# A change to a kernel

A Trainium2 kernel in raw Bass. Each change is traced through the code before it is run; then its result is given, and at the end why.

## The inputs

From the reference program:

~~~python
D_MODEL = 1024
BATCH = 1
SEQ = 1024
DEPTH = 2
DEC_BATCH = 8
DEC_SEQ = 1
PAST_LEN = 4096
PAGE_SIZE = 128
HEAD_DIM = 64
A_WIDTH = D_MODEL // 2
CONV_W = 3
B_HEADS = (D_MODEL // 2) // HEAD_DIM
B_KV_HEADS = 2
SWA_WINDOW = 128
C_WIDTH = D_MODEL // 2
POOL_WINDOWS = (2, 4, 8, 16)
POOL_GROUPS = len(POOL_WINDOWS)
POOL_GC = C_WIDTH // POOL_GROUPS
POOL_PAD = max(POOL_WINDOWS) - 1
D_HEADS = (D_MODEL // 2) // HEAD_DIM
DIL_PATTERNS = ((128, 1), (512, 4), (2048, 16))
DIL_MAX_WINDOW = max(w for w, _ in DIL_PATTERNS)
MEM_LEN = 256
CA_HEADS = 4
CA_HEAD_DIM = D_MODEL // CA_HEADS
FFN_HIDDEN = -(-8 * D_MODEL // (3 * 256)) * 256
N_EVEN = (DEPTH + 1) // 2
N_ODD = DEPTH // 2
EVEN_IN = 3 * A_WIDTH + (B_HEADS + 2 * B_KV_HEADS) * HEAD_DIM
EVEN_SPLITS = (A_WIDTH, 2 * A_WIDTH, 3 * A_WIDTH, 3 * A_WIDTH + B_HEADS * HEAD_DIM,
               3 * A_WIDTH + (B_HEADS + B_KV_HEADS) * HEAD_DIM)
EVEN_MIX = A_WIDTH + B_HEADS * HEAD_DIM
RMS_EPS = 1e-6
~~~

The reference program's inputs, by name, type and shape:

~~~text
x_prompt: float32 [1, 1024, 1024]
x_sample: float32 [8, 1, 1024]
mem_prompt: float32 [1, 256, 1024]
cache_conv: float32 [1, 8, 2, 512]
cache_swa_k: float32 [1, 8, 128, 2, 64]
cache_swa_v: float32 [1, 8, 128, 2, 64]
state_pool: float32 [1, 8, 15, 512]
cache_dil_k: float32 [1, 8, 2048, 8, 64]
cache_dil_v: float32 [1, 8, 2048, 8, 64]
cache_mem_k: float32 [2, 8, 256, 4, 256]
cache_mem_v: float32 [2, 8, 256, 4, 256]
norm_mix: float32 [2, 1024]
norm_ca: float32 [2, 1024]
norm_mem: float32 [2, 1024]
norm_ffn: float32 [2, 1024]
norm_final: float32 [1024]
w_in_even: float32 [1, 1024, 2304]
conv_w: float32 [1, 3, 512]
sinks: float32 [1, 8]
w_out_even: float32 [1, 1024, 1024]
w_in_odd: float32 [1, 1024, 2048]
pool_w: float32 [1, 4, 128, 128]
pool_scale: float32 [1, 512]
w_out_odd: float32 [1, 1024, 1024]
w_ca_q: float32 [2, 1024, 1024]
w_ca_kv: float32 [2, 1024, 2048]
w_ca_o: float32 [2, 1024, 1024]
w_ffn_in: float32 [2, 1024, 5632]
w_ffn_out: float32 [2, 2816, 1024]
~~~

## The kernel

This version passes the check below. Parts that the changes do not touch are left out, as marked.

~~~python
from contextlib import ExitStack
import numpy as np
import concourse.bass as bass
from concourse import mybir
F32 = mybir.dt.float32
F32R = mybir.dt.float32r
ALU = mybir.AluOpType
ACT = mybir.ActivationFunctionType
AX_X = mybir.AxisListType.X
P = 128
D = 1024
SEQ = 1024
BATCH_S = 8
TOK = SEQ + BATCH_S
CH = D // P
TILE = TOK // 3
TILES = [(0, TILE), (TILE, 2 * TILE), (2 * TILE, TOK)]
MEM = 256
FFN = 2816
FFN_STEPS = FFN // 256
HEAD = 64
# ... lines 22 to 30 left out
GAINS = ["mix0", "mix1", "ca0", "ca1", "mem0", "mem1", "ffn0", "ffn1", "final"]
# ... lines 32 to 36 left out
RING = {"swa": 3, "dil": 2, "mem": 2}
def tile_plan(name):
    three = lambda who: [(b, who) for b in range(3)]
    if name == "kv0":
        return three("dve") * 2
    if name == "att0":
        return [(b, "dve") for b in (0, 1)] * 6
    if name.startswith("out") or name.startswith("caout"):
        return three("dve") * 2
    if name.startswith("cross"):
        return [(b, "dve") for b in (0, 1, 2, 0, 1, 2, 0, 1, 2, 0)]
    if name.startswith("ffnpre"):
        return three("dve")
    if name.startswith("ffnend"):
        return three("dve") * 11
    if name.startswith("ffn"):
        return three("dve") * 12
    if name == "pool1":
        return three("dve") * 4
    if name == "att1":
        return three("dve") * 6
    return []
# ... lines 59 to 98 left out
            events |= {"tile_done": len(plan), "freed_dve": len(plan)}
# ... lines 100 to 107 left out
def at(event, phase, turn=0, k=0):
    base = CREDIT.get(event, 0)
    for name, turns, _, events in PHASES:
        per = events.get(event, 0)
        if name == phase:
            return turn * per + (base + k)
        base += turns * per
    raise KeyError(phase)
def chunk_ready(source):
    def value(t, k):
        if source.startswith("into_mix0"):
            return at("lo_ready", source, 0, CH * t + k + 1)
        if source.startswith("into"):
            return at("lo_ready", source, 0, 12 * (k // 4) + 4 * t + 4) if k % 4 == 0 else None
        if "out" in source:
            return at("lo_ready", source, 3, 3 + t + 1) if k == 0 else None
        return at("lo_ready", source, 0, 4 * t + k // 2 + 1) if k % 2 == 0 else None
    return value
# ... lines 126 to 128 left out
    before = [j for j in range(p - 1, -1, -1) if plan[j][0] == bank]
# ... lines 130 to 176 left out
def slot_value(layer, crossing, turn, part=0):
    base, per = (0, 1) if layer == 0 else (8, 1) if crossing else (4, 2)
    return turn * (16 * per) + 16 * (base + part + 1)
def stored_before(layer, crossing, turn, part=0):
# ... lines 181 to 191 left out
def program(nc, dram):
    ctx = ExitStack()
    with ctx:
# ... lines 195 to 204 left out
        h_hi = place("h_hi", [P, CH, TOK], F32R)
        h_lo = place("h_lo", [P, CH, TOK], F32R)
# ... lines 207 to 210 left out
        gains = place("gains", [P, len(GAINS), CH])
# ... lines 212 to 221 left out
        places = {}
        def over(*items, start=None):
            at_, out = start or region, []
            for name, shape, dt in items:
                places[name] = at_
                out.append(place(name, shape, dt, offset=at_))
                at_ += -(-int(np.prod(shape[1:])) * 4 // 32) * 32
            return out
        def over_h(*items):
            assert sum(-(-int(np.prod(shape[1:])) * 4 // 32) * 32 for _, shape, _ in items) <= 2 * CH * TOK * 4
            return over(*items, start=h_place)
        (mix0, q0, k0, v0, vnat0, vnew0, qd0, ps0, smask0, drawn0, mask0, ks0, vs0, conv_u, cgate, conv_t, stash,
         cur, sink8, rs2) = over(
            ("mix0", [P, CH, TOK], F32), ("q0", [P, TOK], F32), ("k0", [P, TOK], F32), ("v0", [P, TOK], F32),
# ... lines 236 to 238 left out
            ("conv_u", [P, 2 + TOK], F32), ("cgate", [P, TOK], F32), ("conv_t", [P, TOK], F32),
            ("stash", [P, PAIRS, STASH], F32), ("cur", [P, STASH], F32), ("sink8", [P, 3], F32),
            ("rs2", [P, TOK], F32))
        p0_over_v = over(("p0_over_v", [P, 2, 512], F32), start=places["v0"])[0]
        p0_last, pt0 = over(("p0_last", [P, 512], F32), ("pt0", [P, 512], F32), start=places["rs2"] + 4 * TOK)
        p0 = [p0_over_v[:, 0, :], p0_over_v[:, 1, :], p0_last[:, :]]
        (mix1, q1, k1, v1, vnat1, vnew1, qd1, p1_ring, pt1, ps1, smask1, drawn1, mask1, kv_slot1) = over(
            ("mix1", [P, CH, TOK], F32), ("q1", [P, TOK], F32), ("k1", [P, TOK], F32), ("v1", [P, TOK], F32),
# ... lines 247 to 249 left out
        p1 = [p1_ring[:, 0, :], p1_ring[:, 1, :]]
        (_, pool_u, pool_a, pool_b, pool_d, pool_hist, pool_w, pool_rcp, pool_gain, pool_s) = over(
            ("mix1_", [P, CH, TOK], F32), ("pool_u", [P, POOL_PAD + TOK], F32), ("pool_a", [P, POOL_PAD + SEQ], F32),
            ("pool_b", [P, POOL_PAD + SEQ], F32), ("pool_d", [P, 2, TOK], F32),
            ("pool_hist", [P, 4, BATCH_S, POOL_PAD], F32), ("pool_w", [P, 4, P], F32), ("pool_rcp", [P, 4, 16], F32),
            ("pool_gain", [P, 4], F32), ("pool_s", [P, 2, BATCH_S], F32))
# ... lines 256 to 262 stand in the diff
        mixc, kv_slotc, qc, kc, vnatc, pc_ring, psc, mem_rs = over_h(
            ("mixc", [P, CH, TOK], F32), ("kv_slotc", [P, BATCH_S * 512], F32), ("qc", [P, 2, TOK], F32),
            ("kc", [P, 2, MEM], F32), ("vnatc", [P, 2, MEM], F32), ("pc_ring", [P, 2, 256], F32), ("psc", [P, 256], F32),
            ("mem_rs", [P, MEM], F32))
        vc = over(("vc", [P, 2, MEM], F32), start=places["pc_ring"])[0]
        p_c = [pc_ring[:, 0, :], pc_ring[:, 1, :]]
        drawnc = over(("drawnc", [P, 512], F32), start=places["qc"])[0]
        answer = over(("answer", [P, CH, TOK], F32))[0]
        hid_hi, hid_lo, gate, hid, sq_all = over(
            ("hid_hi", [P, 2, TOK], F32R), ("hid_lo", [P, 2, TOK], F32R), ("gate", [P, TOK], F32), ("hid", [P, TOK], F32),
            ("sq_all", [P, CH, TOK], F32))
        lin3 = ctx.enter_context(nc.psum_tensor("linear", [P, 3 * 512], F32))
        lin = [lin3[:, 512 * i:512 * i + 512] for i in range(3)]
        ps_s = ctx.enter_context(nc.psum_tensor("ps_scores", [P, 1024], F32))
        ps_t = ctx.enter_context(nc.psum_tensor("ps_turned", [P, 1024], F32))
        ps_o = ctx.enter_context(nc.psum_tensor("ps_mixed", [P, 512], F32))
        score_banks = {kind: [(ps_s[:, :], ps_s[:, 512:1024]), (lin3[:, 0:1024], lin3[:, 512:1024])] for kind in ("dil", "mem")}
        score_banks["swa"] = [(ps_s[:, 0:512], ps_s[:, 512:1024]), (ps_t[:, 512:1024], lin3[:, 1024:1536])]
        sq_banks = [ps_t[:, 512:1024], ps_o[:, :]]
        sum_banks = [ps_s[:, 0:512], ps_s[:, 512:1024], ps_t[:, 0:512]]
        names = sorted({e for _, _, _, ev in PHASES for e in ev})
        sem = {n: ctx.enter_context(nc.semaphore(n)) for n in names}
# ... lines 285 to 293 left out
        def flat(ap):
            return ap if len(ap.shape) == 2 else ap.rearrange("p a n -> p (a n)")
# ... lines 296 to 301 left out
        def _(sp):
            sp.dma_start(gains[:], dram["gains"]).then_inc(loads["consts"], 16)
            sp.dma_start(ident[:], dram["ident"]).then_inc(loads["consts"], 16)
            sp.dma_start(token_mask[:], dram["token_mask"]).then_inc(loads["consts"], 16)
            for half in range(2):
                c = slice(4 * half, 4 * half + 4)
                sp.dma_start(x[:, c, 0:TILE], dram["x"][:, c, 0:TILE]).then_inc(loads[f"x0{half}"], 16)
# ... lines 309 to 315 left out
        def _(pool):
# ... lines 317 to 321 left out
            with pool.Fori(0, N_UNITS // 2) as i:
                for s in range(2):
# ... lines 324 to 326 left out
                    for half in range(2):
                        c = slice(D // 2 * half, D // 2 * half + D // 2)
                        pool.tensor_scalar(w_hi[:, s, c], w_raw[:, s, c], 1.0, 0.0, ALU.mult, ALU.add).then_inc(pool_hi, 1)
                    for half, event in enumerate(("half_split", "unit_split")):
                        c = slice(D // 2 * half, D // 2 * half + D // 2)
                        pool.wait_ge(pool_hi, 4 * i + (2 * s + half + 1))
# ... lines 333 to 335 left out
        def _(pe):
            def past_waits():
                pe.sem_inc(gate_sem["pe"], 1)
            def sums(t, value):
                a, b = TILES[t]
                pe.wait_ge(sem["added"], value)
                pe.matmul(sum_banks[t][:, 0:b - a], ones[:], rs[:, a:b], start=True, stop=True).then_inc(sem["summed"], 1)
            def sums_after(phase):
                for t in range(3):
                    sums(t, at("added", phase, 3, 3 + t + 1))
            def enter(phase):
                pe.wait_ge(sem["freed_dve"], at("freed_dve", phase))
            def passes(out, slot, terms, unit_first=False, ready=None, second_half=None, pause=None):
                n = len(terms)
                for k, (cols, hi, lo) in enumerate(terms):
# ... lines 351 to 356 left out
                    for j, (w, a) in enumerate(((w_hi, hi), (w_hi, lo), (w_lo, hi))):
                        mm = pe.matmul(out, w[:, slot, cols], a, start=(k == 0 and j == 0), stop=(k == n - 1 and j == 2))
                        if unit_first and k == 0 and j == 0:
                            mm.then_inc(sem["unit_started"], 1)
                mm.then_inc(sem["tile_done"], 1)
            def unit(phase, turn, u, p, tiles, hi, lo, ready=None, after=None, slot=None, pause=None):
                pe.wait_ge(sem["half_split"], at("half_split", phase, turn, u + 1))
                for t, (a, b) in enumerate(tiles):
                    bank = tile_plan(phase)[p][0]
                    name, value = bank_wait(phase, turn, p)
                    pe.wait_ge(sem[name], value)
                    passes(lin[bank][:, 0:b - a], u % 2 if slot is None else slot,
                           [(slice(P * k, P * k + P), hi[:, k, a:b], lo[:, k, a:b]) for k in range(CH)],
                           unit_first=(t == 0), ready=ready and (lambda k: ready(t, k)),
                           second_half=at("unit_split", phase, turn, u + 1) if t == 0 else None,
                           pause=pause and (lambda: pause(t)))
                    if after:
                        after(t)
                    p += 1
                return p
            def turn_values(phase, turn, k, v, n, new):
# ... lines 378 to 381 left out
                pe.transpose(ps_o[0:BATCH_S, 0:P], v[:, SEQ:TOK], ident[:]).then_inc(sem["v_turned"], 1)
            def attention_step(phase, turn, kind, q, k, vnat, vnew, qd, p, pt, ps, ks, vs, drawn, emptied, part=0, slots=None, turn_v=None):
# ... lines 384 to 386 left out
                def step(what, job):
                    s, t = jobs_before + order_s(kind, job), jobs_before + order_t(job, n)
                    if what == "S":
# ... lines 390 to 395 left out
                        if job == "sample":
# ... lines 397 to 409 left out
                            for j, (o, w, a) in enumerate(todo):
                                mm = pe.matmul(o, w, a, start=(j < 4), stop=(j >= len(todo) - 4), skip_group_check=True)
                        elif kind == "mem":
                            for c in range(2):
                                mm = pe.matmul(sc[:, 0:MEM], q[:, c, P * job:P * job + P], k[:, c, :],
                                               start=(c == 0), stop=(c == 1))
                        else:
                            kb, nb = key_blocks(kind, job)
                            qb, heads = JOBS[kind][job]
                            for u, h in enumerate(heads):
                                r = HEAD * h
                                for o in range(0, nb * P, 512):
                                    w = min(512, nb * P - o)
                                    mm = pe.matmul(scores[u][:, o:o + w], q[r:r + HEAD, P * qb:P * qb + P],
                                                   k[r:r + HEAD, P * kb + o:P * kb + o + w], start=True, stop=True)
                        mm.then_inc(sem["scored"], 1)
                        if job == "sample" and turn_v:
                            turn_v()
                    elif what == "T":
# ... lines 429 to 434 left out
                        if job == "sample":
                            nkb = 2 if kind == "mem" else ks.shape[2] // P
                            for b in range(nkb):
                                mm = pe.transpose(ps_t[:, P * b:P * b + P], ps[:, P * b:P * b + P], ident[:])
                            if kind != "mem":
                                mm = pe.transpose(ps_t[0:BATCH_S, P * nkb:P * nkb + P], sel[kind][:], ident[:])
                        else:
                            for u in range(len(JOBS[kind][job][1])):
                                for b in range(key_blocks(kind, job)[1]):
                                    o = STRIDE[kind] * u + P * b
                                    mm = pe.transpose(ps_t[:, o:o + P], p[job % RING[kind]][:, o:o + P], ident[:])
                        mm.then_inc(sem["turned"], 1)
                    elif what == "R":
                        pe.wait_ge(sem["drawn"], at("drawn", phase, turn, part + 1))
                        past_waits()
                        for b in range(4 if kind == "mem" else 2):
                            mm = pe.transpose(ps_t[:, P * b:P * b + P], drawn[:, P * b:P * b + P], ident[:])
                        mm.then_inc(sem["redrawn"], 1)
                    else:
# ... lines 454 to 457 left out
                        if job == "sample":
# ... lines 459 to 473 left out
                            for j, (o, w, a) in enumerate(todo):
                                mm = pe.matmul(o, w, a, start=(j < 4), stop=(j >= len(todo) - 4), skip_group_check=True)
                        elif kind == "mem":
                            for c in range(2):
                                for m in range(2):
                                    mm = pe.matmul(ps_o[:, P * c:P * c + P], vnat[:, m, P * c:P * c + P],
                                                   pt[:, P * m:P * m + P], start=(m == 0), stop=(m == 1))
                        else:
                            kb, nb = key_blocks(kind, job)
                            for m in range(nb):
                                for u, h in enumerate(JOBS[kind][job][1]):
                                    r = HEAD * h
                                    o = STRIDE[kind] * u + P * m
                                    mm = pe.matmul(ps_o[r:r + HEAD, 0:P], vnat[:, kb + m, r:r + HEAD],
                                                   pt[:, o:o + P], start=(m == 0), stop=(m == nb - 1))
                        mm.then_inc(sem["mixed"], 1)
# ... lines 490 to 494 left out
            def linear_out(phase, hi, lo, source):
                enter(phase)
                with pe.Fori(0, 4) as i:
                    p = 0
                    for u in range(2):
                        p = unit(phase, i, u, p, TILES, hi, lo, chunk_ready(source) if u == 0 else None)
            def cross(l):
                ph = f"cross{l}"
                sums_after(f"out{l}")
                pe.wait_ge(sem["mem_added"], at("mem_added", f"norm_ca{l}", 0, 3))
                pe.matmul(ps_o[:, 0:MEM], ones[:], mem_sum[:], start=True, stop=True).then_inc(sem["mem_summed"], 1)
                enter(ph)
                pe.wait_ge(sem["mem_lo"], at("mem_lo", f"norm_ca{l}", 0, 2))
                with pe.Fori(0, CA_HEADS) as i:
                    p = unit(ph, i, 0, 0, [(0, MEM)], mem_hi, mem_lo)
                    p = unit(ph, i, 1, p, TILES, g_hi, g_lo, chunk_ready(f"out{l}"))
                    for u in (2, 3):
                        p = unit(ph, i, u, p, [(0, MEM)], mem_hi, mem_lo)
                    p = unit(ph, i, 4, p, TILES, g_hi, g_lo)
                    p = unit(ph, i, 5, p, [(0, MEM)], mem_hi, mem_lo)
                    def turn_mem_values():
                        pe.wait_ge(sem["freed_dve"], at("freed_dve", ph, i, 10))
                        pe.wait_ge(sem["mixed_out"], at("mixed_out", ph, i))
                        for c in range(2):
                            for m in range(2):
                                mm = pe.transpose(ps_t[:, MEM * m + P * c:MEM * m + P * c + P], vc[:, c, P * m:P * m + P],
                                                  ident[:])
                        mm.then_inc(sem["v_turned"], 1)
                    pe.wait_ge(sem["freed_dve"], at("freed_dve", ph, i, 9))
                    attention(ph, i, "mem", qc, kc, vnatc, None, qdc, p_c, ptc, psc,
                              kv_slotc[:, :].rearrange("p (b c n) -> p b c n", b=BATCH_S, c=2),
                              kv_slotc[:, :].rearrange("p (b m d) -> p b m d", b=BATCH_S, m=2), drawnc,
# ... lines 527 to 533 stand in the diff
                def down(ph, i, u, p, last=False):
                    pe.wait_ge(sem["half_split"], at("half_split", ph, i, u + 1))
                    for t, (a, b) in enumerate(TILES):
                        pe.wait_ge(sem["hid_lo"], at("hid_lo", ph, i, 3 + t + 1))
                        for n in range(4):
                            name, value = bank_wait(ph, i, p)
                            pe.wait_ge(sem[name], value)
                            passes(lin[tile_plan(ph)[p][0]][:, 0:b - a], (u + 1) % 2,
                                   [(slice(512 * k + P * n, 512 * k + P * n + P), hid_hi[:, k, a:b], hid_lo[:, k, a:b])
                                    for k in range(2)], unit_first=(t == 0 and n == 0),
                                   second_half=at("unit_split", ph, i, u + 1) if t == 0 and n == 0 else None)
                            p += 1
# ... lines 546 to 552 stand in the diff
                        p = project(f"ffn{l}", i, u, p)
                    for u in (4, 5):
                        p = down(f"ffn{l}", i, u, p)
                p = 0
                for u in range(3):
                    p = project(f"ffnend{l}", 0, u, p)
                for u in (3, 4):
# ... lines 560 to 562 left out
            p = unit("kv0", 0, 0, 0, TILES, h_hi, h_lo, chunk_ready("into_mix0"),
                     after=lambda t: sums(t, at("added", "into_mix0", 0, CH * (t + 1))))
            p = unit("kv0", 0, 1, p, TILES, h_hi, h_lo)
            turn_values("kv0", 0, k0, v0, ("freed_dve", at("freed_dve", "kv0", 0, 6)), ("att0", 0, 0))
            enter("att0")
            pe.wait_ge(loads["att0"], ATT0_LOADS)
            with pe.Fori(0, PAIRS) as i:
                step = attention_step("att0", i, "swa", q0, k0, vnat0, vnew0, qd0, p0, pt0, ps0, ks0, vs0, drawn0,
                                      [("v_ready", at("v_ready", "kv0", 0, 1))])
                def woven(position):
                    if position == 1:
                        pe.wait_ge(sem["freed_dve"], at("freed_dve", "att0", i, 3))
                    for what, job in WOVEN.get(position, ()):
                        step(what, job)
                p = unit("att0", i, 0, 0, TILES, h_hi, h_lo)
                for u in (1, 2, 3):
                    p = unit("att0", i, u, p, TILES, h_hi, h_lo, pause=lambda t: woven(6 * u - 6 + 2 * t + 1),
                             after=lambda t: woven(6 * u - 6 + 2 * t + 2))
# ... lines 581 to 593 left out
            for g in range(4):
                p = unit("pool1", 0, g, p, TILES, h_hi, h_lo, chunk_ready("into_mix1") if g == 0 else None,
                         after=(lambda t: sums(t, at("added", "into_mix1", 0, CH * (t + 1)))) if g == 0 else None)
# ... lines 597 to 603 left out
            with pe.Fori(0, PAIRS // 2) as i:
                p = 0
                for part in range(2):
                    for u in range(3):
                        p = unit("att1", i, 3 * part + u, p, TILES, h_hi, h_lo)
                    pe.wait_ge(sem["freed_dve"], at("freed_dve", "att1", i, 9 * part + 6))
                    attention("att1", i, "dil", q1, k1, vnat1, vnew1, qd1, p1, pt1, ps1,
# ... lines 611 to 613 left out
                              turn_v=lambda: turn_values("att1", i, k1, v1, ("freed_dve", at("freed_dve", "att1", i, 9 * part + 9)),
                                                         ("att1", i, part * (len(JOBS["dil"]) + 1))),
                              slots=slot_value(1, 0, i, part))
            linear_out("out1", h_hi, h_lo, "split1")
            cross(1)
            linear_out("caout1", g_hi, g_lo, "casplit1")
            ffn(1)
            sums(2, at("added", "into_final", 0, 24))
        @block.scalar
        def _(act):
            def past_waits():
                act.sem_inc(gate_sem["act"], 1)
            def copy(out, in_, **kw):
                return act.activation(out, in_, ACT.Copy, **kw)
            def roots(name):
                for t, (a, b) in enumerate(TILES):
                    act.wait_ge(sem["summed"], at("summed", name, 0, t + 1))
                    act.activation(rs[:, a:b], sum_banks[t][:, 0:b - a], ACT.Sqrt, bias=eps[:, 0:1], scale=1.0 / D
                                   ).then_inc(sem["rooted"], 1)
            def follow(source, turn, k, n, a, b, sq=None):
                g, hi, _ = INTO[source]
                xs = x[:, n, a:b]
                gain = gains[:, g, n]
                if sq is None:
                    act.wait_ge(sem["added"], at("added", source, turn, k - 1))
                past_waits()
                act.activation(sq_banks[k % 2][:, 0:b - a] if sq is None else sq, flat(xs), ACT.Square
# ... lines 641 to 651 stand in the diff
                act.wait_ge(sem["tile_done"], at("tile_done", phase))
                for t, (a, b) in enumerate(TILES):
                    for q in range(4):
                        c = slice(2 * q, 2 * q + 2)
                        copy(hi[:, c, a:b], mix[:, c, a:b]).then_inc(sem["hi_ready"], 1)
                act.wait_ge(sem["lo_ready"], at("lo_ready", phase, 0, 12))
            def values_in(vnat, vnew, phase, turn, k):
                act.wait_ge(sem["v_turned"], at("v_turned", phase, turn, k + 1))
                copy(vnat[:, :, :], ps_t[:, 0:1024].rearrange("p (b d) -> p b d", b=QB))
                copy(vnew[:, :], ps_o[0:BATCH_S, 0:P]).then_inc(sem["v_ready"], 1)
            def attention(phase, turn, kind, mix, chunk, p, pt, ps, drawn, part=0, values=None, turned_v=None, store=None):
                n = len(JOBS[kind])
                before = part * (n + 1)
                scale = 1.0 / 16.0 if kind == "mem" else 1.0 / 8.0
                nkb = {"swa": 1, "dil": 3, "mem": 2}[kind]
                wide = 512 if kind == "mem" else 256
                for g, group in enumerate(groups(kind, emptying=True)):
                    if store and g == len(JOBS[kind]):
                        store()
                    for what, job in group:
                        s, t = before + order_s(kind, job), before + order_t(job, n)
                        o = order_s(kind, job) % 2
                        if what == "S":
# ... lines 675 to 679 left out
                            for u, h in enumerate(heads):
                                c = 2 * o + u
                                if job == "sample":
                                    dst = ps[:, :]
                                else:
                                    at_ = STRIDE[kind] * u
                                    dst = p[job % RING[kind]][:, at_:at_ + P * key_blocks(kind, job)[1]]
# ... lines 687 to 691 left out
                                mm = act.activation(dst, src, ACT.Exp, scale=scale, bias=bias[0:m, c:c + 1],
                                                    accum_out=den[0:m, c:c + 1])
                            mm.then_inc(sem["exped"], 1)
# ... lines 695 to 699 left out
                        elif what == "T":
                            act.wait_ge(sem["turned"], at("turned", phase, turn, t + 1))
                            if job == "sample":
                                mm = copy(pt[:, 0:P * nkb], ps_t[:, 0:P * nkb])
                                if kind != "mem":
                                    mm = copy(pt[0:BATCH_S, P * nkb:P * nkb + P], ps_t[0:BATCH_S, P * nkb:P * nkb + P])
                            else:
                                mm = copy(heads_view(pt, kind, job), heads_view(ps_t, kind, job))
                            mm.then_inc(sem["turned_in"], 1)
                        elif what == "R":
                            act.wait_ge(sem["redrawn"], at("redrawn", phase, turn, part + 1))
                            past_waits()
                            if kind == "mem":
                                for half in range(2):
                                    a, o = SEQ + 4 * half, 260 * half
                                    mm = copy(mix[:, bass.ds(chunk, 2), a:a + 4],
                                              ps_t[:, o:o + 256].rearrange("p (c n) -> p c n", c=2)[:, :, 0:128:33])
                            else:
                                for h in range(2):
                                    r = HEAD * h
                                    mm = copy(mix[r:r + HEAD, bass.ds(chunk, 1), SEQ:TOK].rearrange("p a (c n) -> p (a c) n", c=2),
                                              ps_t[r:r + HEAD, h:h + 272].rearrange("p (c n) -> p c n", c=2)[:, :, 0:136:34])
                            mm.then_inc(sem["mixed_out"], 1)
                        elif job == "sample":
                            act.wait_ge(sem["mixed"], at("mixed", phase, turn, t + 1))
                            past_waits()
                            copy(drawn[:, 0:wide], ps_o[:, 0:wide]).then_inc(sem["drawn"], 1)
                        else:
                            act.wait_ge(sem["mixed"], at("mixed", phase, turn, t + 1))
                            past_waits()
                            if kind == "mem":
                                mm = copy(mix[:, bass.ds(chunk, 2), P * job:P * job + P],
                                          ps_o[:, 0:2 * P].rearrange("p (c n) -> p c n", c=2))
                            else:
                                qb, heads = JOBS[kind][job]
                                r, r_end = HEAD * heads[0], HEAD * (heads[-1] + 1)
                                mm = copy(mix[r:r_end, bass.ds(chunk, 1), P * qb:P * qb + P],
                                          ps_o[r:r_end, 0:P].rearrange("p (a n) -> p a n", a=1))
                            mm.then_inc(sem["mixed_out"], 1)
            def cross(l):
                ph = f"cross{l}"
                with act.Fori(0, CA_HEADS) as i:
                    act.wait_ge(sem["tile_done"], at("tile_done", ph, i, 1))
                    act.dma_start(kv_slotc[:, :], dram["mem_cache_k"][l, bass.ds(i, 1)].rearrange("a p n -> p (a n)")
                                  ).then_inc(loads["k_slot"], 16)
                    act.wait_ge(sem["freed_dve"], at("freed_dve", ph, i, 5))
                    act.dma_start(dram["mem_k"][l, bass.ds(i, 1)].rearrange("a p c n -> p (a c) n"), kc[:]).then_inc(stored["k"], 16)
                    act.wait_ge(sem["freed_dve"], at("freed_dve", ph, i, 10))
                    act.dma_start(dram["mem_v"][l, bass.ds(i, 1)].rearrange("a p c n -> p (a c) n"), vc[:]).then_inc(stored["v"], 16)
                    def values_turned():
                        act.wait_ge(sem["v_turned"], at("v_turned", ph, i, 1))
                        copy(vnatc[:, :, :], ps_t[:, 0:512].rearrange("p (m d) -> p m d", m=2)).then_inc(sem["v_ready"], 1)
# ... lines 752 to 758 left out
            def ffn(l):
                def gates(ph, i, p):
                    for t, (a, b) in enumerate(TILES):
                        act.wait_ge(sem["freed_dve"], at("freed_dve", ph, i, p + t + 1))
                        act.activation(gate[:, a:b], gate[:, a:b], ACT.Silu).then_inc(sem["gated"], 1)
                def highs(ph, i, c):
                    for t, (a, b) in enumerate(TILES):
                        act.wait_ge(sem["hid_done"], at("hid_done", ph, i, 3 * c + t + 1))
                        copy(hid_hi[:, c, a:b], hid[:, a:b]).then_inc(sem["hid_hi"], 1)
# ... lines 768 to 778 left out
                act.wait_ge(sem["tile_done"], at("tile_done", ph, 0, 9))
                for half in range(2):
                    for t, (a, b) in enumerate(TILES):
                        for n in range(4):
                            k = 12 * half + 4 * t + n
                            act.wait_ge(sem["freed_dve"], at("freed_dve", ph, 0, 9 + k + 1))
# ... lines 785 to 788 left out
            for t, (a, b) in enumerate(TILES):
# ... lines 790 to 799 left out
                if t == 1:
                    for dst, name in ((ks0, "swa_k"), (vs0, "swa_v"), (stash, "stash"), (mask0, "mask0"), (smask0, "smask0")):
                        act.dma_start(dst[:], dram[name]).then_inc(loads["att0"], 16)
# ... lines 803 to 805 left out
            act.wait_ge(sem["freed_dve"], at("freed_dve", "kv0", 0, 6))
            act.dma_start(dram["swa_k_out"], k0[:, SEQ - P:TOK]).then_inc(stored["k"], 16)
            act.dma_start(dram["swa_v_out"], v0[:, SEQ - P:TOK]).then_inc(stored["v"], 16)
            values_in(vnat0, vnew0, "kv0", 0, 0)
            with act.Fori(0, PAIRS) as i:
                def store_conv():
                    act.wait_ge(sem["freed_dve"], at("freed_dve", "att0", i, 9))
                    act.dma_start(dram["conv_out"][bass.ds(i, 1)].rearrange("a p n -> p (a n)"), conv_u[:, SEQ:2 + TOK]
                                  ).then_inc(stored["u"], 16)
                attention("att0", i, "swa", mix0, i + 4, p0, pt0, ps0, drawn0, store=store_conv)
            def out_and_memory(l, mix):
                ph = f"norm_ca{l}"
                act.wait_ge(sem["mixed_out"], at("mixed_out", f"split{l}"))
                act.wait_ge(sem["freed_dve"], at("freed_dve", f"split{l}"))
                act.dma_start(mem_raw[:], dram["mem"]).then_inc(loads[f"mem{l}"], 16)
                split(f"split{l}", mix, f"att{l}", h_hi)
                act.wait_ge(loads[f"mem{l}"], 16)
                g = GAINS.index(f"mem{l}")
# ... lines 824 to 839 stand in the diff
            out_and_memory(0, mix0)
            cross(0)
            ffn(0)
            act.wait_ge(sem["added"], at("added", "into_mix1", 0, 24))
            for dst, name in ((pool_hist, "pool_hist"), (pool_w, "pool_w"), (pool_rcp, "pool_rcp"), (pool_gain, "pool_gain")):
                act.dma_start(dst[:], dram[name]).then_inc(loads["pool1"], 16)
            act.wait_ge(loads["pool1"], 64)
            def pool_out(g):
                for t, (a, b) in enumerate(TILES):
                    act.wait_ge(sem["pooled"], at("pooled", "pool1", 0, 3 * g + t + 1))
                    copy(mix1[:, g, a:b], sum_banks[t][:, 0:TILE], scale=pool_gain[:, g:g + 1]
                         ).then_inc(sem["pooled_out"], 1)
            for g in range(4):
                act.wait_ge(sem["freed_dve"], at("freed_dve", "pool1", 0, 3 * g + 3))
                act.dma_start(dram["pool_out"][g], pool_u[:, SEQ:POOL_PAD + TOK]).then_inc(stored["u"], 16)
# ... lines 855 to 861 left out
            with act.Fori(0, PAIRS // 2) as i:
                for part in range(2):
                    act.dma_start(kv_slot1[:, :], dram["dil_k"][bass.ds(2 * i + part, 1)].rearrange("a p n -> p (a n)")
                                  ).then_inc(loads["k_slot"], 16)
                    act.wait_ge(sem["freed_dve"], at("freed_dve", "att1", i, 9 * part + 9))
                    act.dma_start(dram["dil_k_out"][bass.ds(2 * i + part, 1)].rearrange("a p n -> p (a n)"), k1[:, :]
                                  ).then_inc(stored["k"], 16)
                    act.dma_start(dram["dil_v_out"][bass.ds(2 * i + part, 1)].rearrange("a p n -> p (a n)"), v1[:, :]
                                  ).then_inc(stored["v"], 16)
                    attention("att1", i, "dil", mix1, 2 * i + (4 + part), p1, pt1, ps1, drawn1, part=part,
                              values=(kv_slot1[:, :], dram["dil_v"][bass.ds(2 * i + part, 1)].rearrange("a p n -> p (a n)")),
# ... lines 873 to 876 left out
            for t, (a, b) in enumerate(TILES):
                for half in range(2):
                    act.wait_ge(sem["answered"], at("answered", "norm_final", 0, 2 * t + half + 1))
                    c = slice(4 * half, 4 * half + 4)
# ... lines 881 to 886 left out
        def _(dve):
            steps = [0]
            def past_waits():
                dve.sem_inc(gate_sem["dve"], 1)
            def zero(name):
                dve.memset(ones[:], 1.0)
                dve.memset(rs[:], 0.0).then_inc(sem["zeroed"], 1)
# ... lines 894 to 900 stand in the diff
                dve.tensor_tensor(rs[:, a:b], sq_banks[k % 2][:, 0:b - a] if sq is None else sq, rs[:, a:b], ALU.add
                                  ).then_inc(sem["added"], 1)
            def low_part(source, turn, k, n, a, b):
                g, hi, lo = INTO[source]
                dve.wait_ge(sem["hi_ready"], at("hi_ready", source, turn, k + 1))
                past_waits()
                dve.scalar_tensor_tensor(flat(lo[:, n, a:b]), flat(x[:, n, a:b]), gains[:, g, n],
                                         flat(hi[:, n, a:b]).bitcast(F32), ALU.mult, ALU.subtract).then_inc(sem["lo_ready"], 1)
# ... lines 909 to 913 left out
            def split(phase, mix, hi, lo):
                for t, (a, b) in enumerate(TILES):
                    for q in range(4):
                        c = slice(2 * q, 2 * q + 2)
                        dve.wait_ge(sem["hi_ready"], at("hi_ready", phase, 0, 4 * t + q + 1))
                        dve.tensor_tensor(lo[:, c, a:b], mix[:, c, a:b], hi[:, c, a:b].bitcast(F32), ALU.subtract
                                          ).then_inc(sem["lo_ready"], 1)
# ... lines 921 to 938 stand in the diff
                scale = 1.0 / 16.0 if kind == "mem" else 1.0 / 8.0
                def width(job):
                    return ps.shape[1] if job == "sample" else P * key_blocks(kind, job)[1]
                def place_of(job, u):
                    if job == "sample":
                        return ps[:, :]
                    return p[job % RING[kind]][:, STRIDE[kind] * u:STRIDE[kind] * u + width(job)]
                def bias_of(job):
# ... lines 947 to 951 left out
                    if kind == "mem":
                        dve.tensor_reduce(peak[0:m, 2 * o:2 * o + 1], scores[0][0:m, 0:MEM], AX_X, ALU.max).then_inc(sem["peaked"], 1)
# ... lines 954 to 969 left out
                    dve.tensor_scalar(bias[0:m, c], peak[0:m, c], -scale, None, ALU.mult).then_inc(sem["biased"], 1)
                def normalise(job):
# ... lines 972 to 977 left out
                    if kind == "swa":
                        dve.tensor_tensor(peak[0:m, c], den[0:m, c], sink_exp[0:m, c], ALU.add).then_inc(sem["sunk"], 1)
# ... lines 980 to 987 left out
                    else:
                        for u in range(len(heads)):
                            dst = place_of(job, u)
# ... lines 991 to 1001 left out
            def spread(q, qd, ph, turn, part, at_freed):
                dve.wait_ge(sem["freed_dve"], at_freed)
# ... lines 1004 to 1006 left out
                dve.tensor_copy(cols[HEAD:P, 1:2 * P:34], q[HEAD:P, SEQ:TOK]).then_inc(sem["q_spread"], 1)
            def cross(l):
                ph = f"cross{l}"
                dve.wait_ge(sem["tile_done"], at("tile_done", ph, 0, 1))
                dve.memset(qdc[:], 0.0).then_inc(dve_step, 1)
                dve.wait_ge(dve_step, CROSS_STEP[l])
                with dve.Fori(0, CA_HEADS) as i:
# ... lines 1014 to 1022 left out
                    dve.wait_ge(sem["freed_dve"], at("freed_dve", ph, i, 9))
# ... lines 1024 to 1033 left out
            def ffn(l):
# ... lines 1035 to 1037 left out
                def hidden(ph, i, c, p, gated):
                    for t, (a, b) in enumerate(TILES):
                        empty(ph, i, p + t, hid[:, a:b], rs[:, a:b])
                        dve.wait_ge(sem["gated"], at("gated", ph, i, gated + t + 1))
                        dve.wait_ge(sem["freed_dve"], at("freed_dve", ph, i, p + t + 1))
                        dve.tensor_tensor(hid[:, a:b], hid[:, a:b], gate[:, a:b], ALU.mult).then_inc(sem["hid_done"], 1)
# ... lines 1044 to 1046 left out
                def add(ph, i, first, half, t, n):
                    a, b = TILES[t]
                    p = first + 12 * half + 4 * t + n
                    dve.wait_ge(sem["tile_done"], at("tile_done", ph, i, p + 1))
                    dve.tensor_tensor(x[:, 4 * half + n, a:b], lin[tile_plan(ph)[p][0]][:, 0:TILE],
                                      x[:, 4 * half + n, a:b], ALU.add).then_inc(sem["freed_dve"], 1)
# ... lines 1053 to 1068 left out
                def squares(k, o, chain):
                    half, t, n = order[k]
                    a, b = TILES[t]
                    add_square(source, 0, k, a, b, sq=sq_all[:, 4 * half + n, a:b], order=o, chain=chain)
                def low(k):
                    half, t, n = order[k]
# ... lines 1075 to 1112 left out
            with dve.Fori(0, PAIRS) as i:
                def step(k):
                    dve.wait_ge(dve_step, i * DVE_PER_TURN + (DVE_BASE + k))
                dve.tensor_copy(cur[:], stash[:, bass.ds(i, 1), :].rearrange("p a n -> p (a n)")).then_inc(dve_step, 1)
                step(1)
                dve.tensor_scalar(sink8[:], cur[:, 19:22], 8.0, None, ALU.mult).then_inc(dve_step, 1)
# ... lines 1119 to 1126 left out
                for position in range(2 * FILL_TILES + 1):
# ... lines 1128 to 1130 left out
                    if position == 14:
# ... lines 1132 to 1134 left out
                        dve.tensor_tensor(conv_t[:, :], conv_t[:, :], rs[:, :], ALU.mult).then_inc(dve_step, 1)
# ... lines 1136 to 1138 left out
                    elif position % 2 == 0 and 3 <= f < 6:
                        if t == 0:
                            dve.wait_ge(stored["u"], 16 * i + 16)
                        dve.wait_ge(sem["freed_dve"], at("freed_dve", "att0", i, 3 + t + 1))
                        empty("att0", i, 6 + t, conv_u[:, 2 + a:2 + b], cgate[:, a:b])
                    elif position % 2 == 0 and f >= 6:
                        empty("att0", i, 9 + t, flat(mix0[:, bass.ds(i, 1), a:b]), conv_t[:, a:b])
# ... lines 1146 to 1153 left out
                    if position == 12:
                        dve.wait_ge(sem["freed_dve"], at("freed_dve", "att0", i, 9))
                        dve.tensor_scalar(conv_t[:, 0:SEQ], conv_u[:, 0:SEQ], cur[:, 0:1], None, ALU.mult)
                        dve.tensor_scalar(conv_t[:, SEQ:TOK], past(0), cur[:, 0:1], None, ALU.mult).then_inc(dve_step, 1)
                        step(3)
                    if position == 13:
                        dve.scalar_tensor_tensor(conv_t[:, 0:SEQ], conv_u[:, 1:SEQ + 1], cur[:, 1:2], conv_t[:, 0:SEQ],
                                                 ALU.mult, ALU.add)
                        dve.scalar_tensor_tensor(conv_t[:, SEQ:TOK], past(1), cur[:, 1:2], conv_t[:, SEQ:TOK], ALU.mult, ALU.add
                                                 ).then_inc(dve_step, 1)
                        step(4)
# ... lines 1165 to 1185 stand in the diff
                dve.wait_ge(sem["mem_rsqrted"], at("mem_rsqrted", ph, 0, 1))
            out_and_memory(0, mix0)
            cross(0)
            ffn(0)
            dve.wait_ge(loads["pool1"], 64)
            steps[0] = POOL_STEP
            def chained(op):
# ... lines 1193 to 1196 left out
            for g, w in enumerate(POOL_WINDOWS):
# ... lines 1198 to 1202 left out
                dve.wait_ge(sem["freed_dve"], at("freed_dve", "pool1", 0, 3 * g + 3))
# ... lines 1204 to 1206 left out
                for dst in (pool_a, pool_b, pool_a, pool_b)[:g + 1]:
                    n -= have
                    chained(dve.tensor_tensor(dst[:, 0:n], src[:, have:have + n], src[:, 0:n], ALU.add))
                    src, have = dst, 2 * have
# ... lines 1211 to 1296 left out
def host_inputs(i):
    fm = lambda a: np.ascontiguousarray(a)
    out = {"w": unit_list(i)}
    xs = np.concatenate([i["x_prompt"][0], i["x_sample"][:, 0]])
# ... lines 1301 to 1364 left out
~~~

## The check

Each version is built for the chip and then run in the instruction-level simulator with its race detector on. The run must end, and the outputs must be finite and agree with the reference within bounds. A version can fail by a data race, a semaphore race, a deadlock, NaN or inf, wrong values, a read of memory that it has not written, or a refusal by the build. The simulator fills memory that was never written with NaN and refuses most reads of bytes that still belong to an earlier tile.

## Change 1, to the kernel above

~~~diff
--- before.py
+++ after.py
@@ -256,7 +256,7 @@
         g_hi, g_lo, mem_hi, mem_lo, ptc, qdc = over(
             ("g_hi", [P, CH, TOK], F32R), ("g_lo", [P, CH, TOK], F32R), ("mem_hi", [P, CH, MEM], F32R),
             ("mem_lo", [P, CH, MEM], F32R), ("ptc", [P, 256], F32), ("qdc", [P, 2, BATCH_S, 8], F32))
-        mem_half = over(("mem_half", [P, MEM], F32))[0]
+        mem_half = over(("mem_half", [P, MEM], F32), start=places["mem_hi"] - 4 * TOK)[0]
         mem_raw = over(("mem_raw", [P, CH, MEM], F32), start=places["mem_lo"])[0]
         mem_sum = over(("mem_sum", [P, MEM], F32), start=places["ptc"])[0]
         ones = over(("ones", [P, P], F32), start=places["qdc"])[0]
@@ -527,7 +527,6 @@
                               [("freed_dve", at("freed_dve", ph, i, 10))], turn_v=turn_mem_values,
                               slots=slot_value(l, 1, i))
             def ffn(l):
-                sums_after(f"caout{l}")
                 enter(f"ffnpre{l}")
                 def project(ph, i, u, p):
                     return unit(ph, i, u, p, TILES, h_hi, h_lo, slot=(u + 1) % 2)
@@ -546,7 +545,8 @@
                         if last and l == 1 and t:
                             sums(t - 1, at("added", "into_final", 0, 12 + 4 * t))
                     return p
-                unit(f"ffnpre{l}", 0, 0, 0, TILES, h_hi, h_lo, chunk_ready(f"caout{l}"))
+                unit(f"ffnpre{l}", 0, 0, 0, TILES, h_hi, h_lo, chunk_ready(f"caout{l}"),
+                     after=lambda t: sums(t, at("added", f"caout{l}", 3, 3 + t + 1)))
                 with pe.Fori(0, FFN_STEPS - 1) as i:
                     p = 0
                     for u in range(4):
@@ -641,11 +641,13 @@
                                ).then_inc(sem["squared"], 1)
                 if hi is not None:
                     copy(flat(hi[:, n, a:b]), flat(xs), scale=gain).then_inc(sem["hi_ready"], 1)
+            def follow_turn(phase, i):
+                for p in range(6):
+                    act.wait_ge(sem["freed_dve"], at("freed_dve", phase, i, p + 1))
+                    follow(phase, i, p, bass.ds(2 * i + p // 3, 1), *TILES[p % 3])
             def follow_out(phase):
                 with act.Fori(0, 4) as i:
-                    for p in range(6):
-                        act.wait_ge(sem["freed_dve"], at("freed_dve", phase, i, p + 1))
-                        follow(phase, i, p, bass.ds(2 * i + p // 3, 1), *TILES[p % 3])
+                    follow_turn(phase, i)
             def split(phase, mix, before, hi):
                 act.wait_ge(sem["mixed_out"], at("mixed_out", phase))
                 act.wait_ge(sem["freed_dve"], at("freed_dve", phase))
@@ -824,16 +826,15 @@
                 def mem_squares(half):
                     act.activation(ps_s[:, :].rearrange("p (c n) -> p c n", c=4), mem_raw[:, 4 * half:4 * half + 4, :],
                                    ACT.Square).then_inc(sem["mem_squared"], 1)
-                mem_squares(0)
-                for half in range(2):
-                    for c in range(4 * half, 4 * half + 4):
-                        mm = copy(mem_hi[:, c, :], mem_raw[:, c, :], scale=gains[:, g, c:c + 1])
-                    mm.then_inc(sem["mem_hi"], 1)
-                    if half == 0:
-                        act.wait_ge(sem["mem_added"], at("mem_added", ph, 0, 1))
-                        mem_squares(1)
+                for i in range(4):
+                    follow_turn(f"out{l}", i)
+                    if i < 2:
+                        act.wait_ge(sem["mem_added"], at("mem_added", ph, 0, i))
+                        mem_squares(i)
+                        for c in range(4 * i, 4 * i + 4):
+                            mm = copy(mem_hi[:, c, :], mem_raw[:, c, :], scale=gains[:, g, c:c + 1])
+                        mm.then_inc(sem["mem_hi"], 1)
                 act.wait_ge(sem["mem_added"], at("mem_added", ph, 0, 3))
-                follow_out(f"out{l}")
                 roots(ph)
                 act.wait_ge(sem["mem_summed"], at("mem_summed", ph, 0, 1))
                 act.activation(mem_rs[:], ps_o[:, 0:MEM], ACT.Sqrt, bias=eps[:, 0:1], scale=1.0 / D).then_inc(sem["mem_rooted"], 1)
@@ -894,7 +895,7 @@
                 dve.wait_ge(sem["zeroed"], at("zeroed", name, 0, 1))
             def add_square(source, turn, k, a, b, sq=None, order=None, chain=3):
                 o = k if order is None else order
-                if not isinstance(turn, int) or o >= chain:
+                if not isinstance(turn, int) or turn or o >= chain:
                     dve.wait_ge(sem["added"], at("added", source, turn, o - chain + 1))
                 dve.wait_ge(sem["squared"], at("squared", source, turn, k + 1))
                 past_waits()
@@ -921,18 +922,20 @@
             def empty(phase, turn, p, out, factor, w=TILE):
                 dve.wait_ge(sem["tile_done"], at("tile_done", phase, turn, p + 1))
                 dve.tensor_tensor(out, lin[tile_plan(phase)[p][0]][:, 0:w], factor, ALU.mult).then_inc(sem["freed_dve"], 1)
+            def linear_turn(phase, i):
+                for u in range(2):
+                    for t, (a, b) in enumerate(TILES):
+                        p = 3 * u + t
+                        dve.wait_ge(sem["tile_done"], at("tile_done", phase, i, p + 1))
+                        n = bass.ds(2 * i + u, 1)
+                        xs = flat(x[:, n, a:b])
+                        dve.tensor_tensor(xs, lin[tile_plan(phase)[p][0]][:, 0:TILE], xs, ALU.add
+                                          ).then_inc(sem["freed_dve"], 1)
+                        add_square(phase, i, p, a, b)
+                        low_part(phase, i, p, n, a, b)
             def linear_out(phase):
                 with dve.Fori(0, 4) as i:
-                    for u in range(2):
-                        for t, (a, b) in enumerate(TILES):
-                            p = 3 * u + t
-                            dve.wait_ge(sem["tile_done"], at("tile_done", phase, i, p + 1))
-                            n = bass.ds(2 * i + u, 1)
-                            xs = flat(x[:, n, a:b])
-                            dve.tensor_tensor(xs, lin[tile_plan(phase)[p][0]][:, 0:TILE], xs, ALU.add
-                                              ).then_inc(sem["freed_dve"], 1)
-                            add_square(phase, i, p, a, b)
-                            low_part(phase, i, p, n, a, b)
+                    linear_turn(phase, i)
             def attention_ops(phase, turn, kind, p, ps, mask, smask, part=0):
                 n = len(JOBS[kind])
                 before = part * (n + 1)
@@ -1165,21 +1168,23 @@
             def out_and_memory(l, mix):
                 ph = f"norm_ca{l}"
                 dve.wait_ge(sem["mixed_out"], at("mixed_out", f"split{l}"))
+                split(f"split{l}", mix, h_hi, h_lo)
                 zero(ph)
-                split(f"split{l}", mix, h_hi, h_lo)
                 g = GAINS.index(f"mem{l}")
-                for half, dst in enumerate((mem_sum[:], mem_half[:])):
-                    dve.wait_ge(sem["mem_squared"], at("mem_squared", ph, 0, half + 1))
-                    dve.tensor_reduce(dst, ps_s[:, :].rearrange("p (c n) -> p n c", c=4), AX_X, ALU.add
-                                      ).then_inc(sem["mem_added"], 1)
-                    dve.wait_ge(sem["mem_hi"], at("mem_hi", ph, 0, half + 1))
-                    for c in range(4 * half, 4 * half + 4):
-                        op = dve.scalar_tensor_tensor(mem_lo[:, c, :], mem_raw[:, c, :], gains[:, g, c:c + 1],
-                                                      mem_hi[:, c, :].bitcast(F32), ALU.mult, ALU.subtract)
-                    op.then_inc(sem["mem_lo"], 1)
-                dve.wait_ge(sem["mem_added"], at("mem_added", ph, 0, 2))
-                dve.tensor_tensor(mem_sum[:], mem_sum[:], mem_half[:], ALU.add).then_inc(sem["mem_added"], 1)
-                linear_out(f"out{l}")
+                for i in range(4):
+                    linear_turn(f"out{l}", i)
+                    if i < 2:
+                        dve.wait_ge(sem["mem_squared"], at("mem_squared", ph, 0, i + 1))
+                        dve.tensor_reduce((mem_sum, mem_half)[i][:], ps_s[:, :].rearrange("p (c n) -> p n c", c=4), AX_X, ALU.add
+                                          ).then_inc(sem["mem_added"], 1)
+                        dve.wait_ge(sem["mem_hi"], at("mem_hi", ph, 0, i + 1))
+                        for c in range(4 * i, 4 * i + 4):
+                            op = dve.scalar_tensor_tensor(mem_lo[:, c, :], mem_raw[:, c, :], gains[:, g, c:c + 1],
+                                                          mem_hi[:, c, :].bitcast(F32), ALU.mult, ALU.subtract)
+                        op.then_inc(sem["mem_lo"], 1)
+                    if i == 1:
+                        dve.wait_ge(sem["mem_added"], at("mem_added", ph, 0, 2))
+                        dve.tensor_tensor(mem_sum[:], mem_sum[:], mem_half[:], ALU.add).then_inc(sem["mem_added"], 1)
                 inverse(ph)
                 dve.wait_ge(sem["mem_rooted"], at("mem_rooted", ph, 0, 1))
                 dve.reciprocal(mem_rs[:], mem_rs[:]).then_inc(sem["mem_rsqrted"], 1)
~~~

### Trace

1. Hunks in order.
- `mem_half` moves from the region start to `places["mem_hi"] - 4 * TOK`.
- PE `ffn` loses `sums_after("caout")`. The `ffnpre` unit gets `after=` sums (banks `ps_s` x2 and `ps_t[0:512]`, semaphores `added`, `summed`).
- ACT gets `follow_turn`. `out_and_memory` becomes four Python turns with the memory work after turns 0 and 1 (`ps_s`, `mem_hi`, `mem_squared`, `mem_added`).
- `add_square` waits also when an integer turn is nonzero.
- DVE gets `linear_turn`. `zero(ph)` moves behind `split`, and reduces and `mem_lo` are woven into turns 0 and 1.

2. Place of `mem_half`. `g_lo` is 8·1032·4 = 33024 bytes, a multiple of 32, so `mem_hi` starts at region + 66048. Subtracting 4128 (129·32, aligned) gives region + 61920, which is `g_lo[:, 7, :]`. `mem_half` takes 1024 bytes, columns 0 to 255 of chunk 7. Nothing there is `mix0`, which ends at +33024. The old place was `g_hi[:, 0]`, which ACT now writes in turn 0, before the reduces.

3. Is chunk 7 of `g_lo` written while `mem_half` is live? `low_part` writes `n = 2*i + u`, so chunk 7 is written only at i=3, u=1. `mem_half` is written by the reduce after turn 1 and read by the add right after it, behind `mem_added` 2. All three are DVE instructions in a FIFO queue. Between the add and the turn 3 write, DVE also waits on `added` values that its own later instructions raise. In `cross`, PE reads chunk 7 only after `chunk_ready("out")` = `lo_ready` turn 3, 3+t+1. At t=0, p=3, the write covers columns 0:344 and so all of `mem_half`.

4. Could attention data or a store still use those bytes? The reduce follows `linear_turn(1)`, which waits for `tile_done` of `out`, so PE is past attention. It also waits `squared` and `hi_ready`, which ACT raises only after `split` and `act.wait_ge(loads[f"mem{l}"], 16)`. Old `g_lo` writes came behind that same ACT prefix through `mem_squared`; the new ones come behind it through `squared`. Most waits on `stored` are in lines left out, but no printed line removes one.

5. `g_hi` over `mix`: does ACT overwrite `mix` before DVE has read it? ACT `split` ends with `act.wait_ge(sem["lo_ready"], at("lo_ready", phase, 0, 12))`, twelve low parts, every read of `mix`. Only then does `follow_turn` 0 copy into `g_hi`. That order stands.

6. `zero(ph)` after `split`. It writes `ones` (512 bytes at `qdc`) and `rs`, then waits `zeroed`. DVE `split` touches neither. PE reads `ones` only after an `added` count of `out`, which follows `zero`. `mem_raw` arrives at `mem_lo`, beside those bytes and not over them. Nobody reads early.

7. Memory handshake by hand, layer 0, with mem_added base 0.
- ACT `follow_turn` 0, wait `mem_added` ≥ 0, square chunks 0-3 into `ps_s`, `mem_squared` 1, copy `mem_hi` 0-3, `mem_hi` 1.
- DVE `linear_turn` 0, wait `mem_squared` 1, reduce to `mem_sum`, `mem_added` 1, wait `mem_hi` 1, `mem_lo` 1.
- ACT `follow_turn` 1 needs `freed_dve` of turn 1, which DVE reaches. It waits `mem_added` 1, so `ps_s` is free, and squares chunks 4-7.
- DVE reduces to `mem_half`, `mem_added` 2, `mem_lo` 2, waits `mem_added` 2, adds, `mem_added` 3.

Turns 2 and 3 have no memory part. Afterwards ACT waits 3, already raised or coming without need of ACT. Layer 1 starts at base 3 with the same steps. No circle forms. Totals stay 2, 3, 2, 2.

8. `mem_lo` is written in place over `mem_raw`. Are chunks 4i.. still to be squared or copied? ACT issues `mem_squares(i)`, then the copies whose last raises `mem_hi`, and ACT is strict FIFO. DVE waits `mem_hi` i+1, and touches only chunks 4i to 4i+3. Turn 1 squares chunks 4-7, untouched by turn 0.

9. PSUM banks. The running squares use `ps_t[512:1024]` and `ps_o`; memory squares use both `ps_s` banks; the linear tiles use `lin3`. During `out`, no PE instruction targets `ps_s`. `sums_after("out")` begins at `added` turn 3, 4, which DVE raises after the turn 1 reduce, its last read of `ps_s`; ACT's last write there came before that reduce. The memory matmul into `ps_o` comes behind `sums(2)` with `added` turn 3, 6, the last read of square k=5 in `ps_o`. No two engines meet.

10. `add_square` with integer turns. Turn 0, k=0..2: no wait, but `zero` waited `zeroed`, and each t uses its own columns of `rs`. k=3 waits base+1, the add of k=0. Turn 1, k=0: `turn` is true, waits base+6-2 = base+4, the add of turn 0, k=3, same columns. Turn 3, k=5: base+18+3 = base+21, the add of k=2 in that turn. Exact. The `into_*` calls printed pass turn 0, so theirs stay unchanged.

11. `follow` in turn i waits `added` at 6i+k-1. Turn 2, k=0 gives base+11, thus the add of turn 1, k=4 that used bank 0. This is right, and the sum is unaffected by unrolling. `bass.ds(2*i + u, 1)` with an integer keeps the size-1 dimension, so `flat` and the `[P,1]` gain keep their shapes. Operands stay SBUF or PSUM on ACT and DVE; DVE takes at most one PSUM tensor.

12. PE `ffnpre`. Tile t waits for `lo_ready` caout turn 3, 3+t+1; low part p follows the add of p, so sums' wait 3+t+1 on `added` is met soon or already. Must anything free a bank from sums first? The three tiles use three `lin` banks whose earlier users are of `caout`, covered by `enter`. Even if DVE needs all of `rs` before the first empty, PE issues all three tiles and all three sums without DVE emptying one. No deadlock.

13. Do these later sums race? `sums(t)` reads `rs[:, a:b]`; ACT writes those columns only after `summed` t+1. The banks `ps_s` and `ps_t[0:512]` are apart from `sq_banks`. The tile's accumulation group has stopped before the sum matmul and lies in another bank. `ones` at `qdc` is beyond the FFN buffers (14·4128 = 57792 bytes). Three sums replace three, so `summed` counts hold. The zeroing for `caout` is in unprinted lines and the diff does not touch it.

14. Weighing. No fault followed to an end. The riskiest new access is the reduce into `mem_half` inside `g_lo` chunk 7, closed by `n = bass.ds(2 * i + u, 1)` reaching 7 only in turn 3. The residual risk lies in left-out lines around `stored`. The forecast is that the version passes.

Verdict before the run: it passes the check (chance of passing: 88 in 100).

### Result

The version passed the check. It also gave the right result on a Trainium2 chip.

## Why change 1 passed

A near version read memory that it had not written, or went out of bounds:

~~~text
RuntimeError: Attempt to read data for sbuf tensor g_hi_114 (id: 71) accessed memory that's potentially conflicting with
  - mem_half_120 (line 202, 
~~~

From that version to this one:

~~~diff
--- before.py
+++ after.py
@@ -257,5 +257,5 @@
             ("g_hi", [P, CH, TOK], F32R), ("g_lo", [P, CH, TOK], F32R), ("mem_hi", [P, CH, MEM], F32R),
             ("mem_lo", [P, CH, MEM], F32R), ("ptc", [P, 256], F32), ("qdc", [P, 2, BATCH_S, 8], F32))
-        mem_half = over(("mem_half", [P, MEM], F32))[0]
+        mem_half = over(("mem_half", [P, MEM], F32), start=places["mem_hi"] - 4 * TOK)[0]
         mem_raw = over(("mem_raw", [P, CH, MEM], F32), start=places["mem_lo"])[0]
         mem_sum = over(("mem_sum", [P, MEM], F32), start=places["ptc"])[0]
@@ -1183,6 +1183,7 @@
                                                           mem_hi[:, c, :].bitcast(F32), ALU.mult, ALU.subtract)
                         op.then_inc(sem["mem_lo"], 1)
-                dve.wait_ge(sem["mem_added"], at("mem_added", ph, 0, 2))
-                dve.tensor_tensor(mem_sum[:], mem_sum[:], mem_half[:], ALU.add).then_inc(sem["mem_added"], 1)
+                    if i == 1:
+                        dve.wait_ge(sem["mem_added"], at("mem_added", ph, 0, 2))
+                        dve.tensor_tensor(mem_sum[:], mem_sum[:], mem_half[:], ALU.add).then_inc(sem["mem_added"], 1)
                 inverse(ph)
                 dve.wait_ge(sem["mem_rooted"], at("mem_rooted", ph, 0, 1))
~~~

The bytes of `mem_half` were easiest to break. `follow_turn` now writes `g_hi` chunk 0 in turn 0, but `mem_half` is filled only after turn 1. The near version still placed it at the region start, on `g_hi[:, 0]`, columns 0 to 255. Its reduce therefore overwrote finished high parts, and a later read of `g_hi` met foreign bytes. The message names both tensors but not the reading instruction; it is likely the PE matmul in `cross`, because `low_part` reads chunk 0 before that reduce.

`start=places["mem_hi"] - 4 * TOK` moves the buffer to region + 61920, which is `g_lo[:, 7]`. `low_part` writes that chunk only at i = 3, u = 1, and `g_hi` is never touched. This holds only because the add now stands under `if i == 1:`. After the loop, as in the near version, it would read `mem_half` once turn 3 had overwritten it; that mixture was not run.

In the starting kernel all the memory work preceded `linear_out`, and on ACT `follow_out` came after the wait for `mem_added` 3, so chunk 0 was still unwritten. The deciding rule, that a scratch buffer's life must not overlap that of the data in its host bytes, comes from the code; the message shows the breach.

The trace in hindsight. The forecast was right. Steps 2 and 3 decided it. Step 2 saw that the old place was `g_hi[:, 0]`, which ACT now writes before the reduces, and step 3 saw that chunk 7 waits for turn 3. Recounted: 8·1032·4 = 33024, 66048 − 4128 = 61920, and tile 0 covers 344 columns against 256. The waits base+4, base+21 and base+11 also agree. Steps 4 and 13 leaned on left-out lines for the `stored` waits and the zeroing for `caout`; the pass settles those for the simulator, and the chip run gave the right result.

To carry over. When work on a scratch buffer overlaid on an output is woven into the loop that fills that output, check that the buffer's first write and last read both precede the first write of the exact chunk it covers.
